# A change to a kernel

A Trainium2 kernel in raw Bass. Each change is traced through the code before it is run; then its result is given, and at the end why.

## The inputs

From the reference program:

~~~python
D_MODEL = 1024
BATCH = 1
SEQ = 1024
DEPTH = 1
CHUNK = 64
NORM_EPS = 1e-6
HG_HEADS = 4
HG_DK = 128
HG_DV = 128
HG_KEY = HG_HEADS * HG_DK
HG_VAL = HG_HEADS * HG_DV
GLA_HEADS = 4
GLA_DK = 64
GLA_DV = 128
GLA_KEY = GLA_HEADS * GLA_DK
GLA_VAL = GLA_HEADS * GLA_DV
GLA_RANK = 16
GLA_TAU = 16.0
ML_HEADS = 4
ML_DK = 64
ML_DV = 128
ML_KEY = ML_HEADS * ML_DK
ML_VAL = ML_HEADS * ML_DV
CONV_K = 4
D_MIX = HG_VAL + GLA_VAL + ML_VAL
SEGMENTS = (
    ("hg_q", HG_KEY), ("hg_f", HG_KEY), ("hg_i", HG_VAL), ("hg_z", HG_VAL),
    ("gla_q", GLA_KEY), ("gla_k", GLA_KEY), ("gla_v", GLA_VAL), ("gla_a", GLA_RANK), ("gla_z", GLA_VAL),
    ("ml_q", ML_KEY), ("ml_k", ML_KEY), ("ml_v", ML_VAL), ("ml_i", ML_HEADS), ("ml_f", ML_HEADS),
    ("ml_o", ML_VAL), ("ml_z", ML_VAL),
)
N_IN = (3 * HG_KEY + HG_VAL) - HG_KEY + HG_VAL + (2 * GLA_KEY + 2 * GLA_VAL + GLA_RANK) + (2 * ML_KEY + 3 * ML_VAL + 2 * ML_HEADS)
_first_inputs = first_inputs
RET_HEADS = 4
def setup_inputs(seed=0):
    out = dict(first_inputs(seed))
    for name, value in second_inputs(seed + 1).items():
        if name != "x":
            out[name + "_2"] = value
    for name, value in third_inputs(seed + 2).items():
        if name != "x":
            out[name + "_3"] = value
    return out
def setup_inputs(seed=0):
    import zlib
    import numpy as np
    out = dict(_drawn_inputs(seed))
    spreads = {}
    factors = {}
    for name, (base, spread) in spreads.items():
        noise = np.random.default_rng([zlib.crc32(name.encode()), seed]).standard_normal(out[name].shape)
        drawn = base * np.exp(spread * noise) if base else spread * noise
        out[name] = jnp.asarray(drawn.astype(out[name].dtype))
    for name, factor in factors.items():
        out[name] = (out[name] * factor).astype(out[name].dtype)
    return out
~~~

## The kernel

This version passes the check below. Parts that the changes do not touch are left out, as marked.

~~~python
import itertools
from contextlib import ExitStack
import numpy as np
import concourse.bass as bass
from concourse import mybir
from concourse.alu_op_type import AluOpType as ALU
ACT = mybir.ActivationFunctionType
F32 = mybir.dt.float32
F32R = mybir.dt.float32r
U32 = mybir.dt.uint32
P = 128
T = 1024
# ... lines 13 to 34 left out
    def __init__(self, eng, sem, base=0):
        self.eng, self.sem, self.base, self.k = eng, sem, base, 0
# ... lines 37 to 71 left out
    def sb(self, name, shape, dt=F32):
        return aligned_tensor(self.nc, self.ctx, f"{self.name}_{name}", shape, dt, self.side)
    def sem(self, name):
        self.sems.append(self.nc.alloc_semaphore(f"{self.name}_{name}"))
        return self.sems[-1]
# ... lines 77 to 93 left out
    def __init__(self, core, st, g1, g2, x, parked, park, room=None):
        self.core, self.g1, self.g2, self.x, self.parked, self.park = core, g1, g2, x, parked, park
# ... lines 96 to 109 left out
        core = self.core
# ... lines 111 to 157 left out
class BorderScale(TokenScales):
    def __init__(self, core, st, g1, g2, x, parked, park, room=None):
        self.core, self.g1, self.g2, self.x, self.parked, self.park = core, g1, g2, x, parked, park
# ... lines 161 to 169 left out
        core = self.core
# ... lines 171 to 185 left out
        for half in range(2):
# ... lines 187 to 196 left out
    def begin(self, pe):
        pe.wait_ge(self.summed, KD)
        for half in range(2):
# ... lines 200 to 215 left out
        for half in range(2):
            act.wait_ge(self.totalled, half + 1)
            act.activation(s[half], s[half], ACT.Ln, bias=self.core.const(NORM_EPS ** 2)).then_inc(self.logged, 1)
        for half in range(2):
            act.wait_ge(self.logged, half + 1)
            act.activation(s[half], s[half], ACT.Exp, scale=-0.5)
def norm_behind_border(core, name, x, halves, stream, out, parked=None, loads=()):
# ... lines 223 to 288 left out
def norm_and_first_tile(core, name, x, halves, stream, out, parked=None, loads=(), park=None):
# ... lines 290 to 349 left out
        self.core, self.x, self.gain, self.diag, self.scale = core, x, gain, diag, pair(core, 2)
# ... lines 351 to 355 left out
        for half in range(2):
# ... lines 357 to 373 left out
        turned, kept, cleared, squared, rooted = (st.sem(n) for n in ("turned", "kept", "cleared", "squared", "rooted"))
# ... lines 375 to 423 left out
class Stream:
# ... lines 425 to 429 left out
        self.rounded, self.cut, self.done, self.passed = (st.sem(f"{name}_{n}") for n in ("rounded", "cut", "done", "passed"))
    def reads(self, y_hi, y_lo):
        self.y_hi, self.y_lo = y_hi, y_lo
# ... lines 433 to 470 left out
    def passes(self, s, halves, nk=KD, part=0, arriving=False):
        y_hi, y_lo = halves
        order = [(half, k) for half in range(2) for k in range(nk)]
        for half, k in sorted(order, key=lambda at: at[1]) if arriving else order:
# ... lines 475 to 495 left out
    def multiply_part(self, pe, out, k, part, halves, y_cut=None):
        nk = KD // 2
        for n, (half, ky, t, w, y, start, stop) in enumerate(
                self.passes(self.slot(k), halves, nk, part, y_cut is not None)):
# ... lines 500 to 506 left out
    def multiply_two(self, pe, out, k, u, per, begin, end, halves, kept, y_cut=None):
        todo = [(part, p) for part in range(2) for p in self.passes(self.slot(k), halves, KD // 2, part)]
        for n, (part, (half, ky, t, w, y, start, stop)) in enumerate(todo):
            if not begin <= n < end:
                continue
            if n == 0:
                pe.wait_ge(self.cut, u * per + (k + 1))
            if start:
                pe.wait_ge(kept[0], kept[1] + (2 * part + half))
            if y_cut is not None and (part, half) == (0, 0) and n % 3 == 0:
                pe.wait_ge(y_cut[0], y_cut[1] + ky + 1)
            ins = pe.matmul(out[:, t], w, y, start=start, stop=stop)
            if stop:
                ins.then_inc(self.done, 1)
    def multiply_and_leave(self, pe, out, k, halves, left):
        pe.wait_ge(self.cut, k + 1)
        for n, (half, ky, t, w, y, start, stop) in enumerate(self.passes(self.slot(k), halves, arriving=True)):
# ... lines 524 to 534 left out
    def multiply(self, pe, out, k, u=0, per=0, begin=0, end=48, free=None, y_cut=None, halves=None):
        arriving = y_cut is not None and (begin, end) == (0, 48)
        for n, (half, ky, t, w, y, start, stop) in enumerate(
# ... lines 538 to 544 left out
            if y_cut is not None and half == 0 and n % 3 == 0 or isinstance(y_cut, tuple) and len(y_cut) == 3 and n == 3:
                if isinstance(y_cut, tuple) and len(y_cut) == 3:
                    if ky == 0:
                        pe.wait_ge(y_cut[2], half + 1)
                    else:
                        pe.wait_ge(y_cut[ky % 2], (ky + 1) // 2)
                elif isinstance(y_cut, tuple):
                    pe.wait_ge(y_cut[ky % 2], ky // 2 + 1)
                else:
                    pe.wait_ge(y_cut, ky + 1)
            ins = pe.matmul(out[:, t], w, y, start=start, stop=stop)
            if stop:
                ins.then_inc(self.done, 2)
        return ins
class Fill:
    def __init__(self, core, st, stream, pair_n, base, before, kinds, places, ring=2):
        self.core, self.stream, self.out, self.slots = core, stream, pair(core, pair_n), 2 * ring
        self.n, self.first, self.per = len(kinds), base + before, before + len(kinds)
        self.kinds, self.places = kinds, places
        self.sb = st.sb("fill_out", [P, 2 * ring, 512])
        self.kept, self.passed = st.sem("fill_kept"), st.sem("fill_passed")
# ... lines 566 to 576 left out
    def begin(self, act):
        for s in self.stored:
            act.sem_inc(s, 16)
    def keep(self, act, u, n):
        i, half, s = n // 2, n % 2, n % self.slots
        (func, bias, *scale), (park, first, stride) = self.kinds[i], self.places[i]
        t = slice(half * 512, half * 512 + 512)
        act.wait_ge(self.stored[s], u * (32 * self.n // self.slots) + 16 * (n // self.slots + 1))
        wait_alone(act, self.stream.done, u * (4 * self.per) + (4 * (self.first + i) + 2 * half + 2), self.passed)
        kw = {} if bias is None else {"bias": self.core.col_at(bias[0], u * bias[2] + bias[1])}
        if scale:
            kw["scale"] = scale[0]
        act.activation(self.sb[:, s, :], self.out[:, t], func, **kw).then_inc(self.kept, 1)
        at = act.snap(u * (stride * P) + first * P)
        act.wait_ge(self.kept, u * (2 * self.n) + (n + 3))
        act.dma_start(park[bass.ds(at, P), t], self.sb[:, s, :]).then_inc(self.stored[s], 16)
# ... lines 593 to 595 left out
    def end(self, act, units):
        for s in range(self.slots):
            act.wait_ge(self.stored[s], units * (32 * self.n // self.slots) + 16)
def joined_and_output_projection(core, name, stream, base, y, gain_of_y, sums, halves, gates, first, others, mixed, back, gain,
# ... lines 600 to 604 left out
    with Stage(core.nc, name) as st:
        sg, first_other, second_other = (st.sb(n, [P, 2, T]) for n in ("sg", "rw", "sb"))
# ... lines 607 to 739 left out
        def _(act):
            for k in range(KD):
                act.activation(halves[0][:, k, :], y[:, k, :], ACT.Copy, scale=core.col(gain_of_y, k)).then_inc(y_rounded, 1)
# ... lines 743 to 746 left out
            for e in range(KD):
                act.wait_ge(loaded[e % 2], 48 * (e // 2) + 48)
                act.activation(sg[:, e % 2, :], sg[:, e % 2, :], ACT.Sigmoid).then_inc(g_ready, 1)
# ... lines 750 to 789 left out
        def _(dve):
            dve.tensor_tensor(acc, acc, sq[:, 1, :], ALU.add).then_inc(part_summed, 1)
            for k in range(KD):
                dve.wait_ge(y_rounded, k + 1)
                dve.scalar_tensor_tensor(halves[1][:, k, :], y[:, k, :], core.col(gain_of_y, k), halves[0][:, k, :],
                                         ALU.mult, ALU.subtract).then_inc(y_cut, 1)
# ... lines 796 to 811 left out
            for e in range(KD):
# ... lines 813 to 816 left out
                dve.tensor_tensor(sg[:, s, :], sg[:, s, :], scale, ALU.mult).then_inc(scaled, 1)
# ... lines 818 to 820 left out
                dve.wait_ge(stream.done, 4 * (base + e + 1))
                dve.tensor_tensor(sg[:, s, :], pair(core, s), sg[:, s, :], ALU.mult).then_inc(gated, 1)
                dve.wait_ge(joined, e + 1)
                dve.wait_ge(gated, e + 1)
                dve.tensor_tensor(mixed[:, e, :], first_other[:, s, :], sg[:, s, :], ALU.add).then_inc(added, 1)
# ... lines 826 to 852 left out
            for j, (half, e) in enumerate(steps):
# ... lines 854 to 861 left out
                dve.wait_ge(stream.done, done_at(j))
# ... lines 863 to 876 left out
class LowerBound:
# ... lines 878 to 882 left out
    def begin(self, dve):
# ... lines 884 to 894 left out
class Gates:
    H = 4
    def __init__(self, core, st, stream, w_a2, gl, rows_dram, room, scratch):
        self.core, self.stream, self.w_a2, self.gl, self.rows_dram = core, stream, w_a2, gl, rows_dram
# ... lines 899 to 919 left out
    def activate(self, act):
        core, step = self.core, Chain(act, self.act_step)
        act.wait_ge(self.stream.done, 4)
# ... lines 923 to 938 left out
    def read_out(self, dve, freed):
        core, gl, H = self.core, self.gl, self.H
        step = Chain(dve, self.dve_step)
        dve.wait_ge(self.stream.done, 4)
# ... lines 943 to 948 left out
        for n in range(2):
# ... lines 950 to 955 left out
            dve.sem_inc(freed[n][0], freed[n][1])
# ... lines 957 to 977 left out
def hg_branch(core, stream, d, gl, half_mask, fill_kinds, fill_places, parts, ahead, y, room):
    ahead, next_in, next_loaded = ahead
    units, order = 4, ["f", "q", "v", "z"]
    BEFORE_GATES = 30
    nt, NE, base = len(order), LEVELS + 1, 1
# ... lines 983 to 986 left out
    with Stage(core.nc, "hg") as st:
# ... lines 988 to 994 left out
        S = {n: st.sem(n) for n in (
            "mask_loaded", "evacuated", "unit_free", "qk_ready", "gate_ready", "log_ready", "expo_ready", "expd",
            "factors", "level_done", "att_kept", "att_whole", "v_turned", "v_kept", "keys_turned", "keys_kept", "update_done",
            "state_ready", "out_done", "squared", "mean_done", "rooted",
            "logged", "dve_step", "passed")}
        A, B = [pair(core, 0), pair(core, 1)], pair(core, 2)
# ... lines 1001 to 1004 left out
        def done(u, t):
# ... lines 1006 to 1093 left out
        def _(act):
# ... lines 1095 to 1097 left out
            with act.Fori(0, units) as u:
                act.wait_ge(stream.done, done(u, 0))
                act.activation(b[:, :], A[1], ACT.Sigmoid, bias=core.col_at("hg_f", u)).then_inc(S["evacuated"], 1)
                act.wait_ge(stream.done, done(u, 1))
# ... lines 1102 to 1104 left out
                for e in range(LEVELS):
                    act.wait_ge(S["expo_ready"], u * NE + (e + 1))
                    act.activation(ex[:, e % 2, :], ex[:, e % 2, :], ACT.Exp).then_inc(S["expd"], 1)
                    if e == 0:
                        act.wait_ge(stream.done, done(u, 2))
                        act.activation(vT[:, :], A[1], ACT.Identity, bias=core.col_at("hg_i", u)) \
                            .then_inc(S["evacuated"], 1)
                        act.wait_ge(stream.done, done(u, 3))
# ... lines 1113 to 1142 left out
        def _(dve):
# ... lines 1144 to 1158 left out
            def keep(n, u):
                wait_alone(dve, S["level_done"], u * (LEVELS + 1) + (n + 1), S["passed"])
                src, dst = chunks(A[n % 2][:, 0:NCH * 64]), chunks(near)
                mask = half_mask[:, n, :]
                if n == 0:
                    ins = dve.tensor_tensor(dst, src, mask.unsqueeze(1).to_broadcast([P, NCH, 64]), ALU.mult)
                else:
                    ins = dve.copy_predicated(dst, mask.bitcast(U32).unsqueeze(1).to_broadcast([P, NCH, 64]), src)
                ins.then_inc(S["att_kept"], 1)
                dve.wait_ge(S["att_kept"], u * LEVELS + (n + 1))
            def unit(u):
# ... lines 1170 to 1175 left out
                dve.sem_inc(S["qk_ready"], 1)
# ... lines 1177 to 1219 left out
def gla_branch(core, stream, base, source, gl, half_mask, fill_kinds, fill_places, parts, ahead, y, gates):
    units, nsub, NE = 2, 2, LEVELS + 1
# ... lines 1222 to 1225 left out
    with Stage(core.nc, "gla", clears_itself=True) as st:
# ... lines 1227 to 1234 left out
        S = {n: st.sem(n) for n in (
            "unit_free", "qk_ready", "expo_ready", "expd", "factors", "level_done", "att_kept", "att_whole", "pe_passed", "v_turned", "v_kept",
            "keys_turned", "keys_kept", "update_done", "state_ready", "out_done", "squared", "mean_done", "rooted",
            "logged", "dve_step", "passed", "rows_exped", "rows_stored")}
        A, B = [pair(core, 0), pair(core, 1)], pair(core, 2)
# ... lines 1240 to 1266 left out
        def _(pe):
            for u in range(units):
                begin, end = span["start"]
# ... lines 1270 to 1340 left out
        def _(act):
            fill.begin(act)
            act.sem_inc(fill.kept, 2)
# ... lines 1344 to 1383 left out
        def _(dve):
# ... lines 1385 to 1394 left out
            def keep(n, u):
                wait_alone(dve, S["level_done"], u * (LEVELS + 1) + (n + 1), S["passed"])
                mask = half_mask[:, n, :]
                for sub in range(nsub):
                    src = chunks(A[sub][:, n % 2 * 512:n % 2 * 512 + 512])
                    dst = chunks(near[:, sub * 512:sub * 512 + 512])
                    if n == 0:
                        ins = dve.tensor_tensor(dst, src, mask.unsqueeze(1).to_broadcast([P, NCH, 64]), ALU.mult)
                    else:
                        ins = dve.copy_predicated(dst, mask.bitcast(U32).unsqueeze(1).to_broadcast([P, NCH, 64]), src)
                ins.then_inc(S["att_kept"], 1)
                dve.wait_ge(S["att_kept"], u * LEVELS + (n + 1))
                if n == 0:
                    dve.memset(chunks(flat(att), nsub * NCH)[64:128, :, 0:64], 0.0)
# ... lines 1409 to 1458 left out
def mlstm_branch(core, stream, base, source, rows_dram, x_park, y, x, y_ml):
    units, nsub, H = 2, 2, 4
# ... lines 1461 to 1464 left out
    with Stage(core.nc, "ml") as st:
# ... lines 1466 to 1478 left out
        S = {n: st.sem(n) for n in (
            "y_rounded", "y_cut", "unit_free", "columns_turned", "columns_kept", "conv_done", "silu_done", "v_turned",
            "v_kept", "expo_ready", "expd", "prod_done", "att_ready", "keys_turned", "keys_kept", "update_done", "state_ready",
            "out_done", "gated", "den_read", "squared", "mean_done", "powered", "rooted", "diag_ready", "spread_done", "out_kept", "added",
            "dve_step")}
        kept_out = st.sb("kept_out", [P, 2, 512])
        A, B, F = [pair(core, 0), pair(core, 1)], pair(core, 2), pair(core, 3)
# ... lines 1486 to 1490 left out
        def _(sp):
# ... lines 1492 to 1514 left out
            for k in range(KD):
                sp.wait_ge(S["y_cut"], k + 1)
# ... lines 1517 to 1626 left out
        def _(act):
            def keep(u, n):
                i, half = u * tiles + n // 2, n % 2
                act.wait_ge(stream.done, 4 * (base + i) + 2 * (half + 1))
                if i:
                    act.wait_ge(S["added"], 2 * (i - 1) + half + 1)
                act.activation(kept_out[:, half, :], F[:, half * 512:half * 512 + 512], ACT.Copy).then_inc(S["out_kept"], 1)
            act.sem_inc(S["out_kept"], 2)
            for e in range(KD):
                act.activation(stream.y_hi[:, e, :], y[:, e, :], ACT.Copy).then_inc(S["y_rounded"], 1)
            for u in range(units):
# ... lines 1638 to 1654 left out
                for sub in range(nsub):
                    act.wait_ge(S["gated"], u * nsub + (sub + 1))
# ... lines 1657 to 1663 left out
        def _(dve):
            steps = 2 * 3 + nsub + nsub + 1 + (NCH - 2) + 4 + nsub
            dve.memset(pre[:, :, 0:3], 0.0).then_inc(S["unit_free"], 1)
            for e in range(KD):
                dve.wait_ge(S["y_rounded"], e + 1)
                dve.tensor_tensor(stream.y_lo[:, e, :], y[:, e, :], stream.y_hi[:, e, :], ALU.subtract).then_inc(S["y_cut"], 1)
            dve.wait_ge(S["unit_free"], 1)
            for u in range(units):
# ... lines 1672 to 1719 left out
                for sub in range(nsub):
                    dve.wait_ge(S["out_done"], u * nsub + (sub + 1))
                    dve.tensor_tensor(og[:, sub, :], og[:, sub, :], A[sub], ALU.mult).then_inc(S["gated"], 1)
# ... lines 1723 to 1747 left out
def narrow_projection(core, name, stream, base, y, dst, border, following):
    nk = KD // 2
    with Stage(core.nc, name) as st:
        y_rounded, y_cut, added = (st.sem(n) for n in ("y_rounded", "y_cut", "added"))
# ... lines 1752 to 1766 left out
        def _(pool):
            for n in range(1, KD // 2):
                stream.cut_tile(pool, base + n)
            pool.wait_ge(stream.done, 4 * (tiles - 1))
# ... lines 1771 to 1788 left out
        def _(act):
            for k in range(nk):
                act.activation(halves[0][:, k, :], y[:, k, :], ACT.Copy).then_inc(y_rounded, 1)
# ... lines 1792 to 1795 left out
        def _(dve):
            for k in range(nk):
                dve.wait_ge(y_rounded, k + 1)
                dve.tensor_tensor(halves[1][:, k, :], y[:, k, :], halves[0][:, k, :], ALU.subtract).then_inc(y_cut, 1)
            scales.gains(dve)
            for e in range(KD):
                if e:
                    scales.sum(dve, e - 1)
                if e == KD - 1:
                    scales.fold(dve)
                    for half in range(2):
                        t = slice(half * 512, half * 512 + 512)
                        dve.wait_ge(stream.done, 4 * base + 2 * e + half + 1)
# ... lines 1809 to 1811 left out
                dve.wait_ge(stream.done, 4 * base + 2 * (e + 1))
                dve.tensor_tensor(dst[:, e, :], out[e % 2], dst[:, e, :], ALU.add).then_inc(added, 1)
O1_TILE = 53
def block_1(core, d):
    AHEAD = 8
    with Stage(core.nc, "b1") as st:
        y_hi, y_lo = (st.sb(n, [P, KD, T], F32R) for n in ("hT_hi", "hT_lo"))
        stream = core.streams[0].reads(y_hi, y_lo)
# ... lines 1820 to 1871 left out
    for h, half, quarter in itertools.product(range(RH), range(2), range(4)):
# ... lines 1873 to 1888 left out
def retention_branch(core, stream, d):
    order = ["q0", "q1", "k0", "k1"] + ["v0", "v1", "v2", "v3"] * 2 + ["g0", "g1", "g2", "g3"]
    nt, kept, units, NV = len(order), len(order) - 4, RH, RDV // P
    with Stage(core.nc, "ret") as st:
# ... lines 1893 to 1902 left out
        S = {n: st.sem(n) for n in (
            "tables", "evacuated", "roped", "prod_done", "att_ready", "q_decayed",
            "keys_turned", "keys_kept", "update_done", "r_ready", "out_done", "o_kept", "v_centred",
            "squared", "added", "var_done", "rooted", "o_ready", "stored", "dve_step", "passed")}
        A, B = pair(core, 0), [pair(core, 2), pair(core, 3)]
# ... lines 1908 to 1984 left out
        def _(act):
            fill.begin(act)
            act.sem_inc(fill.kept, 2)
            act.sem_inc(S["stored"], 16 * NV)
            with act.Fori(0, units) as u:
                for t, what in enumerate(order):
                    src, n = B[t % 2], int(what[1])
                    if what[0] == "v":
                        if n == 3:
                            half = (t - 4) // 4
                            for two in range(2):
                                act.wait_ge(stream.done, u * (4 * tiles) + (4 * t + 2 + 2 * two))
# ... lines 1997 to 2001 left out
                    act.wait_ge(stream.done, u * (4 * tiles) + (4 * t + 4))
# ... lines 2003 to 2080 left out
FIRST_TAPS = 2
# ... lines 2082 to 2091 left out
def convolution_and_projections(core, stream, first_tile, uT, conv_park, o_dram, gates, mixed, x_park, gain, border, following):
# ... lines 2093 to 2097 left out
    with Stage(core.nc, "conv") as st:
# ... lines 2099 to 2108 left out
        sg = part(6, 2)
# ... lines 2110 to 2115 left out
        (evacuated, gate_stored, padded, multiplied, begun, taken, conv_done, h_left, o_rounded, o_cut, o_left, o_rounded_2,
         o_cut_2, o_left_2, gated, added) = (
             st.sem(n) for n in ("evacuated", "gate_stored", "padded", "multiplied", "begun", "taken", "conv_done", "h_left",
                                 "o_rounded", "o_cut", "o_left", "o_rounded_2", "o_cut_2", "o_left_2", "gated", "added"))
# ... lines 2120 to 2129 left out
        y_hi, y_lo = stream.y_hi, stream.y_lo
# ... lines 2131 to 2138 left out
        def _(sp):
            def load_gate(j):
# ... lines 2141 to 2143 left out
                sp.dma_start(sg[:, j % 2, :], gates[row * P:(row + 1) * P, :]).then_inc(g_loaded[j % 2], 16)
# ... lines 2145 to 2203 left out
        def _(pool):
# ... lines 2205 to 2213 left out
            pool.wait_ge(stream.done, 4 * (out + KD - 1))
            following.cut_tile(pool, 0)
        @block.tensor
        def _(pe):
# ... lines 2218 to 2228 left out
            stream.multiply_and_leave(pe, bank(tiles - 1), first_tile + tiles - 1, (y_hi, y_lo), h_left)
            for e in range(KD - 1):
# ... lines 2231 to 2234 left out
                stream.multiply(pe, bank(e), o_tile + e, y_cut=o_cut if e == 0 else None)
            pe.wait_ge(added, KD - 4)
            stream.multiply_and_leave(pe, bank(KD - 1), o_tile + KD - 1, (y_hi, y_lo), o_left)
# ... lines 2238 to 2240 left out
            for e in range(3):
                pe.wait_ge(added, KD - 1 + e)
                stream.multiply(pe, pair(core, e % 2), o_tile_2 + e, y_cut=o_cut_2 if e == 0 else None)
            pe.wait_ge(conv_done, KD)
            add_means(KD - 1, KD).then_inc(mean_done, 1)
            for e in range(3, KD - 1):
                pe.wait_ge(added, KD + e - 1)
                if e == 5:
                    stream.multiply(pe, pair(core, 1), o_tile_2 + e, end=24)
# ... lines 2250 to 2256 left out
                    stream.multiply(pe, pair(core, 1), o_tile_2 + e, begin=24)
# ... lines 2258 to 2260 left out
            stream.multiply_and_leave(pe, pair(core, 1), o_tile_2 + KD - 1, (y_hi, y_lo), o_left_2)
            for e in range(KD - 1):
                pe.wait_ge(added, 2 * KD + e - 1)
                stream.multiply(pe, pair(core, e % 2), conv + e, y_cut=u_cut if e == 0 else None)
# ... lines 2265 to 2267 left out
            stream.multiply_and_leave(pe, pair(core, 1), conv + KD - 1, (y_hi, y_lo), u_left)
            for e in range(KD):
# ... lines 2270 to 2273 left out
                if e < KD - 1:
                    stream.multiply(pe, pair(core, e % 2), out + e, y_cut=mixed_cut if e == 0 else None)
            stream.multiply(pe, pair(core, 1), out + KD - 1, end=36)
            scales.begin(pe)
# ... lines 2278 to 2280 left out
            stream.multiply(pe, pair(core, 1), out + KD - 1, begin=36)
# ... lines 2282 to 2285 left out
        def _(act):
# ... lines 2287 to 2293 left out
            def round_o(k):
                act.wait_ge(o_loaded[k], 16)
                act.activation(y_hi[:, k, :], mixed[:, k, :], ACT.Copy).then_inc(o_rounded, 1)
            for u in range(KD):
                for t, (dst, fn) in enumerate(((sig, ACT.Sigmoid), (val, ACT.Copy), (silu, ACT.Silu))):
# ... lines 2299 to 2303 left out
                    act.wait_ge(stream.done, 4 * (first_tile + n + 1))
# ... lines 2305 to 2320 left out
            for k in range(KD):
# ... lines 2322 to 2324 left out
                else:
                    act.wait_ge(stream.done, 4 * o_tile_2)
                act.activation(y_hi[:, k, :], stage[k % 5], ACT.Copy).then_inc(o_rounded_2, 1)
# ... lines 2328 to 2344 left out
            for k in range(KD):
# ... lines 2346 to 2348 left out
                else:
                    act.wait_ge(stream.done, 4 * conv)
                act.activation(y_hi[:, k, :], uT[:, k, :], ACT.Copy).then_inc(u_rounded, 1)
            for k in range(KD):
# ... lines 2353 to 2355 left out
                act.activation(y_hi[:, k, :], mixed[:, k, :], ACT.Copy).then_inc(mixed_rounded, 1)
# ... lines 2357 to 2360 left out
        def _(dve):
            taps_per = CW - FIRST_TAPS
            def take_taps(first, last):
                for u in range(KD):
                    begin, end = max(first - u * taps_per, 0) + FIRST_TAPS, min(last - u * taps_per, taps_per) + FIRST_TAPS
                    if begin >= end:
                        continue
                    if begin == FIRST_TAPS:
                        dve.wait_ge(begun, FIRST_TAPS * (u + 1))
                    convolve(core, dve, pads[:, u % ring, :], sums(u), u, taken, u * (taps_per + 1), begin, end)
                    if end == CW:
                        dve.sem_inc(conv_done, 1)
# ... lines 2373 to 2377 left out
            def add(j):
                s, k = j % 2, j % KD
                dve.wait_ge(g_loaded[s], 16 * (j // 2) + 16)
                dve.wait_ge(stream.done, 4 * (o_tile + j + 1))
                if j < KD:
                    dve.tensor_tensor(mixed[:, k, :], of_tile(j), sg[:, s, :], ALU.mult).then_inc(added, 1)
                else:
                    dve.tensor_tensor(sg[:, s, :], of_tile(j), sg[:, s, :], ALU.mult).then_inc(gated, 1)
                    dve.wait_ge(gated, j - KD + 1)
                    dve.tensor_tensor(mixed[:, k, :], mixed[:, k, :], sg[:, s, :], ALU.add).then_inc(added, 1)
            def cut_o(k):
                dve.wait_ge(o_rounded, k + 1)
                dve.tensor_tensor(y_lo[:, k, :], mixed[:, k, :], y_hi[:, k, :], ALU.subtract).then_inc(o_cut, 1)
            def cut_o_2(k):
                dve.wait_ge(o_rounded_2, k + 1)
                dve.tensor_tensor(y_lo[:, k, :], stage[k % 5], y_hi[:, k, :], ALU.subtract).then_inc(o_cut_2, 1)
            def cut_conv(k):
                dve.wait_ge(u_rounded, k + 1)
                dve.tensor_tensor(y_lo[:, k, :], uT[:, k, :], y_hi[:, k, :], ALU.subtract).then_inc(u_cut, 1)
            def cut_mixed(k):
                dve.wait_ge(mixed_rounded, k + 1)
                dve.tensor_tensor(y_lo[:, k, :], mixed[:, k, :], y_hi[:, k, :], ALU.subtract).then_inc(mixed_cut, 1)
# ... lines 2400 to 2468 left out
            for e in range(KD):
                if e:
                    scales.sum(dve, e - 1)
                if e == KD - 1:
                    scales.fold(dve)
                    for half in range(2):
                        t = slice(half * 512, half * 512 + 512)
                        dve.wait_ge(stream.done, 4 * (out + e) + 2 * half + 2)
# ... lines 2477 to 2479 left out
                dve.wait_ge(stream.done, 4 * (out + e + 1))
# ... lines 2481 to 2484 left out
        stream = core.streams[1].reads(*halves)
# ... lines 2486 to 2502 left out
    rw, sb = [tile("lo", 0)], []
# ... lines 2504 to 2523 left out
    rw, sb, ssd = (in_tiles(i["w_in_3"][0], t) for t in tile_order_3())
# ... lines 2525 to 2535 left out
def stick_breaking_branch(core, stream, base, y, shared, sb_park, xz_park, gate_park, y_park):
    units, nt, NB = 4, 4, NCH
# ... lines 2538 to 2540 left out
    with Stage(core.nc, "sb") as st:
# ... lines 2542 to 2545 left out
        soft, keep, later, att = (core.xT[:, n:n + 2, :] for n in (0, 2, 4, 6))
# ... lines 2547 to 2549 left out
        S = {n: st.sem(n) for n in (
            "unit_free", "v_turned", "v_kept", "z_done", "mag_ready", "softened", "keep_ready", "keep_rounded", "keep_cut",
            "later_added", "later_rounded", "later_cut", "minus_ready",
            "sum_done", "att_expd", "diag_ready", "out_done", "dve_step", "act_step", "passed")}
# ... lines 2554 to 2670 left out
        def _(act):
            fill.begin(act)
            act.sem_inc(fill.kept, 2)
# ... lines 2674 to 2676 left out
            with act.Fori(0, units) as u:
                step = Chain(act, S["act_step"], u * (NS + NB))
                kept = 0
                for m in range(NB):
# ... lines 2681 to 2690 left out
                    for sub in range(2):
                        act.wait_ge(S["keep_ready"], u * NS + (2 * m + sub + 1))
                        act.activation(keep_hi[:, sub, lo:T], keep[:, sub, lo:T], ACT.Copy).then_inc(S["keep_rounded"], 1)
# ... lines 2694 to 2696 left out
                    while 8 * kept + 8 <= at_sums[m]:
                        fill.keep(act, u, kept)
# ... lines 2699 to 2707 left out
                    while 8 * kept + 8 <= at_exp[m] + BEHIND_SUMS[m]:
                        fill.keep(act, u, kept)
                        kept += 1
                while kept < 2 * fill.n:
                    fill.keep(act, u, kept)
                    kept += 1
                step.ends(NS + NB)
            fill.end(act, units)
        @block.vector
        def _(dve):
            dve.memset(diag[:, :, :], 0.0).then_inc(S["unit_free"], 1)
            with dve.Fori(0, units) as u:
# ... lines 2720 to 2731 left out
                for m in range(NB):
# ... lines 2733 to 2742 left out
                    for sub in range(2):
                        dve.wait_ge(S["softened"], u * NS + (2 * m + sub + 1))
                        if sub:
                            ins = dve.tensor_tensor(keep[:, 1, lo:T], positive[:, lo:T], soft[:, 1, lo:T], ALU.add)
                        else:
                            ins = dve.scalar_tensor_tensor(keep[:, 0, lo:T], Z[0][:, lo:T], 0.0, soft[:, 0, lo:T], ALU.max, ALU.add)
                        step(ins)
                        dve.tensor_tensor(keep[:, sub, lo:lo + C], keep[:, sub, lo:lo + C], core.strict[:, :], ALU.mult) \
                            .then_inc(S["keep_ready"], 1)
                    for sub in range(2):
                        dve.wait_ge(S["keep_rounded"], u * NS + (2 * m + sub + 1))
                        dve.tensor_tensor(keep_lo[:, sub, lo:T], keep[:, sub, lo:T], keep_hi[:, sub, lo:T], ALU.subtract) \
                            .then_inc(S["keep_cut"], 1)
                    if m < NB - 1:
                        for sub in range(2):
                            if m:
                                dve.tensor_tensor(later[:, sub, lo + C:T], later[:, sub, lo + C:T], keep[:, sub, lo + C:T],
                                                  ALU.add)
                            dve.tensor_copy(later[:, sub, lo:lo + C], keep[:, sub, lo:lo + C]).then_inc(S["later_added"], 1)
# ... lines 2762 to 2767 left out
def ssd_gates(core, stream, base, rows_dram, cols, ct, btok, cb, decay_rows, room, xz_park, y_park, xs, o_hi):
    H = SSH
    with Stage(core.nc, "ssdgate") as st:
# ... lines 2771 to 2828 left out
        def _(act):
# ... lines 2830 to 2834 left out
            act.wait_ge(stream.done, 4 * (base + 2))
# ... lines 2836 to 2841 left out
            act.wait_ge(stream.done, 4 * (base + 3))
# ... lines 2843 to 2858 left out
        def _(dve):
# ... lines 2860 to 2862 left out
            dve.wait_ge(stream.done, 4 * (base + 1))
# ... lines 2864 to 2902 left out
def ssd_branch(core, stream, base, xz_park, rows_dram, cols, ct, btok, cb, decay_rows, xs, y_hi, y, sums, y_park, gate_park, out_park):
    units, H = 8, SSH
    colv = cols[:, :].rearrange("p (n c h) -> p n c h", n=3, c=NCH)
    with Stage(core.nc, "ssd") as st:
# ... lines 2907 to 2909 left out
        cdec = st.sb("cdec", [P, T])
        att = st.sb("att", [P, 2, 2, T])
        state = st.sb("state", [P, NCH, 64])
        (pre_set, out_free, conv_done, activated, clamped, expd, att_ready, x_turned, x_ready, update_done, state_ready, out_done,
         z_ready, unit_done, conv_step, dve_step) = (st.sem(n) for n in (
             "pre_set", "out_free", "conv_done", "activated", "clamped", "expd", "att_ready", "x_turned", "x_ready", "update_done",
# ... lines 2916 to 2922 stand in the diff
        acc, sq = raw[1][:, 0, :], raw[1][:, 1:3, :]
        squared, summed = st.sem("squared"), st.sem("summed")
        cdec_ready = st.sem("cdec_ready")
        loaded, z_loaded = ([st.sem(f"{n}{par}") for par in range(m)] for n, m in (("loaded", 2), ("z_loaded", units)))
        A, F, X, U = (pair(core, n) for n in range(4))
        heads = [slice(sub * 64, sub * 64 + 64) for sub in range(2)]
        def slot(u, e):
            return u % 2 * 2 + e
# ... lines 2931 to 2934 left out
        def _(sp):
# ... lines 2936 to 2939 left out
            def load_z(u):
                if u >= 4:
                    sp.wait_ge(y_cut, 4)
# ... lines 2943 to 2954 left out
            def load_gates(u, e):
# ... lines 2956 to 2958 left out
                sp.dma_start(sg[:, s, :], gate_park[at:at + P, :]).then_inc(g_loaded[s], 16)
            def store_part(u, e):
                s, at = slot(u, e), (u * 2 + e) * P
                sp.wait_ge(gated, 4 * u + 2 * e + 4)
                sp.dma_start(out_park[at:at + P, :], sg[:, s, :]).then_inc(stored[s], 16)
# ... lines 2964 to 3007 left out
        def _(pe):
            def turn(u):
                if u:
                    pe.wait_ge(activated, u)
                for c in range(NCH):
                    s = slice(c * C, c * C + C)
# ... lines 3014 to 3020 stand in the diff
                g = u // 4
                for c in range(NCH - 1):
                    for h in heads:
                        ins = pe.matmul(U[h, c * 64:c * 64 + 64], btok[:, c, g * 64:g * 64 + 64], xend[:, c, h],
                                        start=True, stop=True)
                ins.then_inc(update_done, 1)
# ... lines 3027 to 3052 left out
        def _(act):
# ... lines 3054 to 3064 left out
                                         bias=colv[:, 0, c, u * 2 + sub:u * 2 + sub + 1])
                ins.then_inc(clamped, 1)
            def decays(u):
                act.wait_ge(clamped, 2 * u + 2)
                for sub in range(2):
                    a = att[:, u % 2, sub, :]
                    act.activation(a, a, ACT.Exp, scale=-1.0).then_inc(expd, 1)
            def round_y():
# ... lines 3073 to 3113 stand in the diff
                    square(e)
        @block.vector
        def _(dve):
            step = Chain(dve, dve_step)
            def convolve(u):
                x, taps = xs[:, u % 2, :], Chain(dve, conv_step, 3 * (u - 1))
                dve.wait_ge(loaded[u % 2], 16 * ((u - 1) // 2) + 16)
# ... lines 3121 to 3148 left out
                for c in range(1, NCH - 1):
                    ins = dve.scalar_tensor_tensor(state[:, c + 1, :], state[:, c, :], erep[:, c * C + C - 1:c * C + C],
                                                   U[:, c * 64:c * 64 + 64], ALU.mult, ALU.add)
                    if c < NCH - 2:
                        step(ins)
                ins.then_inc(state_ready, 1)
# ... lines 3155 to 3163 stand in the diff
                        dve.wait_ge(y_rounded, k + 1)
                    dve.tensor_tensor(y_lo[:, k, :], raw[b][:, k, :], y_hi[:, k, :], ALU.subtract).then_inc(y_cut, 1)
            def add_squares(u):
                for e in squares(u):
                    if e:
                        dve.wait_ge(squared, e + 1)
# ... lines 3170 to 3173 left out
            dve.sem_inc(out_free, 1)
# ... lines 3175 to 3202 left out
def rwkv_branch(core, stream, w_up, lo, F, shared, y_park, gate_park, sb_park):
    order = ["r", "k", "v", "g"]
    nt, units = 4, 4
    r, k, v, kk, b, lw, cum, bonus = (F[:, n, :] for n in range(8))
    NL = LEVELS - 1
    with Stage(core.nc, "rw") as st:
# ... lines 3209 to 3223 left out
        S = {n: st.sem(n) for n in (
            "up_loaded", "y_stored", "evacuated", "unit_free", "raw_free", "mixed", "silu_done", "low_done", "low_kept",
            "kk_raw", "kk_hi", "squared", "normed", "floored", "log_norm", "rooted", "bonus_raw", "bonus_hi", "bonus_in", "bonus_done", "cum_ready", "expd", "factors", "turned", "tok_ready",
            "prods", "x_kept", "at_ready", "kept", "ak_kept", "level_a", "y_done", "y_kept", "xy_done", "x_ready", "xt_done", "xt_ready",
            "off_done", "off_kept", "g_done", "g_kept", "xo_ready", "w_done", "w_kept", "abr_done", "abr_kept",
            "u_done", "u_kept", "sa_done", "sa_ready", "m_done", "m_scaled", "m_ready", "out_done", "out_hi", "out_cut", "out_kept",
# ... lines 3230 to 3460 left out
        def _(act):
            def keep_full(u, begin, end):
                for n in range(begin // 8, end // 8):
                    fill.keep(act, u, n)
            fill.begin(act)
            act.sem_inc(fill.kept, 2)
            act.wait_ge(stream.done, 4)
# ... lines 3468 to 3470 left out
            with act.Fori(0, units) as u:
                for t in range(nt):
                    act.wait_ge(stream.done, u * (4 * per_unit) + 4 * (RW_UNIT + t + 1))
# ... lines 3474 to 3528 left out
            fill.end(act, units)
# ... lines 3530 to 3545 left out
        def _(dve):
# ... lines 3547 to 3557 left out
            dve.sem_inc(S["raw_free"], 1)
            dve.sem_inc(S["y_stored"], 16)
            per = 4 + 1 + 1 + 2 + 7 + 1 + 1 + 2
            with dve.Fori(0, units) as u:
                step = Chain(dve, S["dve_step"], u * per)
                for t, (dst, what) in enumerate(((r, "r"), (k, "k"), (v, "v"), (yo, "g"))):
# ... lines 3564 to 3570 left out
                    dve.sem_inc(S["raw_free"], 1)
# ... lines 3572 to 3633 left out
                dve.sem_inc(S["sa_ready"], 1)
# ... lines 3635 to 3670 left out
def block_3(core, d):
    nc = core.nc
    with Stage(nc, "b3") as st:
# ... lines 3674 to 3703 left out
        with Stage(nc, "y3", side="right") as st_y:
# ... lines 3705 to 3708 left out
            halves = [st_y.sb(n, [P, KD, T], F32R) for n in ("y_hi", "y_lo")]
# ... lines 3710 to 3801 left out
def build(nc, d, out, index, blocks=(1, 2, 3)):
# ... lines 3803 to 3805 left out
    with ExitStack() as ctx:
# ... lines 3807 to 3809 left out
        core.xT = ctx.enter_context(nc.sbuf_tensor("xT", [P, KD, T], F32))
# ... lines 3811 to 3849 left out
~~~

## The check

Each version is built for the chip and then run in the instruction-level simulator with its race detector on. The run must end, and the outputs must be finite and agree with the reference within bounds. A version can fail by a data race, a semaphore race, a deadlock, NaN or inf, wrong values, a read of memory that it has not written, or a refusal by the build. The simulator fills memory that was never written with NaN and refuses most reads of bytes that still belong to an earlier tile.

## Change 1, to the kernel above

~~~diff
--- before.py
+++ after.py
@@ -2916,7 +2916,7 @@
              "state_ready", "out_done", "z_ready", "unit_done", "conv_step", "dve_step"))
         y_lo = st.sb("o_lo", [P, 4, T], F32R)
         raw = (y[:, 4:8, :], sums)
-        sg, ev = st.sb("sg", [P, 4, T]), st.sb("ev", [P, 2, 512])
+        sg = st.sb("sg", [P, 4, T])
         y_loaded = st.sem("sb_loaded")
         y_rounded, y_cut, kept, gated = (st.sem(n) for n in ("y_rounded", "y_cut", "kept", "gated"))
         g_loaded, stored = ([st.sem(f"{n}{s}") for s in range(4)] for n in ("g_loaded", "stored"))
@@ -3014,7 +3014,7 @@
                     ins = pe.transpose(X[:, s], xs[:, u % 2, s], core.ident[:, :])
                 ins.then_inc(x_turned, 1)
             def fill(u, begin, end):
-                stream.multiply_two(pe, F, base + u, 0, 0, begin, end, (y_hi, y_lo), (kept, 4 * u + 1),
+                stream.multiply_two(pe, F, base + u, 0, 0, begin, end, (y_hi, y_lo), (gated, 4 * u + 1),
                                     y_cut=(y_cut, u) if u % 4 == 0 else None)
             def update(u):
                 pe.wait_ge(x_ready, u + 1)
@@ -3073,41 +3073,28 @@
                 act.wait_ge(y_loaded, 64)
                 for k in range(4):
                     act.activation(y_hi[:, k, :], raw[1][:, k, :], ACT.Copy).then_inc(y_rounded, 1)
-            def keep(u, n):
-                half = n % 2
-                act.wait_ge(gated, 4 * u + n + 1)
-                act.wait_ge(stream.done, 4 * (base + u) + n + 1)
-                act.activation(ev[:, half, :], F[:, half * 512:half * 512 + 512], ACT.Copy).then_inc(kept, 1)
             def square(e):
                 act.wait_ge(y_cut, 8)
                 act.wait_ge(unit_done, e + 1)
                 if e >= 3:
                     act.wait_ge(summed, e - 2)
                 act.activation(sq[:, e % 2, :] if e else acc, y[:, e, :], ACT.Square).then_inc(squared, 1)
-            act.sem_inc(kept, 2)
             act.sem_inc(gated, 2)
             for sub in range(2):
                 clamp(0, sub)
             decays(0)
             for u in range(units):
-                if u == 0:
-                    keep(u, 0)
                 if u + 1 < units:
                     clamp(u + 1, 0)
                 stream.round_tile(act, base + stream.RING - 1 + u)
-                if u:
-                    keep(u, 0)
                 if u + 1 < units:
                     clamp(u + 1, 1)
-                keep(u, 1)
                 if u + 1 < units:
                     decays(u + 1)
-                keep(u, 2)
                 if u + 1 < units:
                     silu(u + 1)
                 act.wait_ge(z_loaded[u], 16)
                 act.activation(y[:, u, :], y[:, u, :], ACT.Silu).then_inc(z_ready, 1)
-                keep(u, 3)
                 if u == 3:
                     round_y()
                 for e in squares(u):
@@ -3155,9 +3142,9 @@
             def gate(u, n):
                 s, half = slot(u, n // 2), n % 2
                 t = slice(half * 512, half * 512 + 512)
-                dve.wait_ge(kept, 4 * u + n + 3)
+                dve.wait_ge(stream.done, 4 * (base + u) + n + 1)
                 dve.wait_ge(g_loaded[s], 16 * (u // 2) + 16)
-                dve.tensor_tensor(sg[:, s, t], sg[:, s, t], ev[:, half, :], ALU.mult).then_inc(gated, 1)
+                dve.tensor_tensor(sg[:, s, t], F[:, t], sg[:, s, t], ALU.mult).then_inc(gated, 1)
             def cut_branch(b):
                 for k in range(4):
                     if b:
~~~

### Trace

1. The diff, in order.
 - Allocation: `ev` ([P, 2, 512], 4096 bytes per partition) goes away; `sg` keeps its shape. The name `kept` is still allocated.
 - `fill`: the start gate passed to `multiply_two` changes from `(kept, 4 * u + 1)` to `(gated, 4 * u + 1)`.
 - ACT: `keep(u, n)` is removed with its two waits (`gated`, `stream.done`), its PSUM read of `F` and its increment of `kept`. `act.sem_inc(kept, 2)` goes; `act.sem_inc(gated, 2)` stays. The five calls of `keep` in the unit loop go.
 - DVE `gate`: the wait on `kept` becomes `stream.done >= 4*(base+u)+n+1`, and the product reads `F[:, t]` (PSUM) with `sg[:, s, t]`.

2. Are the operands of the new product legal? `dve.tensor_tensor(sg[:, s, t], F[:, t], sg[:, s, t], ALU.mult)` has one PSUM input and one SBUF input, output in SBUF, all fp32. The Trainium skill's PSUM page allows VectorE one PSUM tensor input. `F` is `pair(core, 1)`, 1024 fp32 wide, and `t` is one 512-wide half, 2 KiB. Legal.

3. Does the producer count match? `multiply_two` issues 2 parts × 2 halves × 4 ky × 3 passes = 48 matmuls, with a stop every 12 and `then_inc(self.done, 1)`. Group n = 2*part + half ends with done = 4*(base+u)+n+1. `gate(u, n)` waits for exactly that and reads half n % 2. For u=0: base*4+1 to +4. For u=7, n=3: 4*base+32. The read of fresh data is ordered.

4. Is each half of `F` free before it is overwritten? Group G = 4u+n waits for `gated >= G+1`. ACT supplies 2, and each gate adds 1, so G-1 gates must be done, numbers 0 to G-2. G=0 needs 1 and G=1 needs 2, both met by ACT's 2. G=2 needs 3, hence gate 0, which read half 0. G=14 needs 15, hence gates 0 to 12. G=31 needs 32, hence gates 0 to 29. The last reader of the same half is G-2, so PE never overwrites a half still being read. The concurrent pair is one half written and the other read, in different banks, provided `pair` starts on a bank.

5. Could the two sources of `gated` confuse a wait? DVE's first increment needs `stream.done` from group 0, and PE starts group 0 only after `gated >= 1`, which only ACT's increment can supply. ACT's increment therefore precedes every DVE increment. `store_part` waits for `4*u+2*e+4`: for u=0, e=0 that is 4 = 2 + gates 0 and 1, both halves of slot 0. No ambiguous increment appears here.

6. Does dropping `ev` shorten the run-ahead enough to deadlock? Formerly group G needed keep G-2, which needed gate G-4; now it needs gate G-2. Whether a DVE gate stands behind something that PE produces after that fill chunk depends on PE lines 3027 to 3052 and DVE lines 3175 to 3202, which are left out. The shown lines contain no cycle; this stays an open risk.

7. Which waits left ACT with `keep`? For each unit ACT waited until `stream.done` reached 4*(base+u)+1 through +4. `round_tile(act, base + stream.RING - 1 + u)` writes the ring; its body is left out, so its own wait for a freed slot cannot be judged, though `Stream` owns a `passed` semaphore of the sort that `wait_alone` uses on `done`.

8. What follows `keep(3, 3)` in the old order? `keep(u, 3)` came directly before `if u == 3: round_y()`. Its wait was `stream.done >= 4*(base+3)+4`, meaning every group of tiles base to base+3 had finished. `round_y` is shown whole: `act.wait_ge(y_loaded, 64)`, then four `act.activation(y_hi[:, k, :], raw[1][:, k, :], ACT.Copy)`. It overwrites `y_hi`.

9. Who reads `y_hi` at that time? `fill(3, ...)` passes `(y_hi, y_lo)` and reads ky = 0 to 3 in each of its four groups. The next `y_cut` wait in `fill` is at u=4, for values 5 to 8, so unit 3 uses the first branch's content and unit 4 the second. Overwriting `y_hi` before group 15 has finished is a write over live operands of PE.

10. Does another wait close this? Within `round_y` only `y_loaded` remains, which counts loads into `raw[1]` (`sums`), not reads of `y_hi`. Ahead of it at u=3 stand `clamp(4, 0)`, `round_tile(base+RING+2)`, `clamp(4, 1)`, `decays(4)`, `silu(4)` and `z_loaded[3]`. `decays` waits for ACT's own `clamped`. `z_loaded[3]` is a DMA count; `load_z(3)` skips the `y_cut` wait since u < 4. A ring slot for tile base+RING+2 requires at most that tile base+2 is finished, which is 4*(base+3), four short of what is needed.

11. Can `silu(4)` imply the end of fill 3? If it waits for DVE's convolution of unit 4, the old kernel already settles the order: `keep(3, 3)` came after `silu(4)` on ACT, and gate(3, 3) needed that keep, so the convolution could not have stood behind gate(3, 3) on DVE. It therefore carries no proof that gate 15 has run. The clamps depend on PE products of unit 2; where those stand is left out, but the old interleaving, with three keeps of unit 3 after both clamps, suggests those products are issued before the fill ends.

12. Timing at that point: group 14 needs gate(3, 0) and group 15 needs `gated >= 16`, gate(3, 1), both on DVE. ACT is now relieved of four evacuations per unit and no longer tied to them. It can reach `round_y` while PE is still in group 14 or 15, or before them. ACT and PE are independent queues, so nothing but a semaphore could order them.

13. Remaining places. `cut_branch(1)` waits for `y_rounded` and writes `y_lo` on DVE; if it follows gate(3, 3) there, DVE's new wait on `stream.done` protects `y_lo`, but not `y_hi`, which ACT writes first. `square(e)` keeps its own waits. The unused `kept` is harmless, and space shrinks.

14. Weighing: the handoff of `F` is sound. The fault that the printed lines support is the lost order between PE's reads of `y_hi` in `fill(3)` and ACT's writes in `round_y`. A deadlock from the shorter run-ahead is possible but unproven; wrong values would follow only behind the race. The forecast is a data race on `y_hi`.

Verdict before the run: it fails with a data race (chance of passing: 14 in 100).

### Result

The version failed with a data race.

~~~text
RaceCondition: Single-core race (core 0)
WRITE(ssdo_o_hi) without proper synchronization with prior op READ(ssdo_o_hi) which is PE instruction #19035, but this WRITE is only synchronized with PE instructions through #19024.
Prior Instruction I-22304 :  PE Matmult out=[dt.float32@ps_set+1024:[[4096, 128], [1, 512]]] in=[dt.float32r@ssdo_o_hi_set:[[4096, 128], [1, 512]], dt.float32r@w_lo_set+512:[[2048, 128], [1, 128]]] start_tensor_calc=False stop_tensor_calc=False tile_size=(128, 128) tile_position=(0, 0) 
Current Instruction I-22963 : ACT Activation wait:S[ssd_sb_loaded]>=64 out=[dt.float32r@ssdo_o_hi_set:[[4096, 128], [1, 1024]]] in=[dt.float32@y3_sums_set:[[4096, 128], [1, 1024]], 0, 1, 0] func=ActivationFunctionType.Copy  update:S[ssd_y_rounded]++1
~~~

## Trying a fix

Steps 8 to 10 found this fault: `round_y` is the `Activation` I-22963, waiting only for `ssd_sb_loaded` >= 64. Its write of `ssdo_o_hi` conflicts with the read by matmul I-18... in `fill`, PE #19035, while ACT is ordered only through PE #19024. `round_y` needs the lost `stream.done` wait.

~~~diff
--- before.py
+++ after.py
@@ -3072,4 +3072,5 @@
             def round_y():
                 act.wait_ge(y_loaded, 64)
+                act.wait_ge(stream.done, 4 * (base + 4))
                 for k in range(4):
                     act.activation(y_hi[:, k, :], raw[1][:, k, :], ACT.Copy).then_inc(y_rounded, 1)
~~~

The count 4 * (base + 4) covers all groups of `fill(3)`, so `y_hi` is free; `y_rounded` passes that order to `cut_branch(1)` and `y_lo`. The old `keep(3, 3)` waited for the same count here, so a new deadlock is unlikely, and tile base+4 cannot start before `y_cut`. Another order lost with `keep`, in left-out lines, is the remaining risk. A pass is likely. Chance of passing: 83 in 100.

The patched version passed the check.

The run confirms that the added wait ends the race on `y_hi`; the patched version was not run on a chip. It cures the fault and keeps the whole change. It gives up only ACT's freedom to enter `round_y` before `fill(3)` ends. One identifier is false: the cause's "matmul I-18..." should be I-22304, PE #19035. The try left open whether another order was lost in left-out lines; the check reports none.

## Why change 1 failed

The rule is that a write over a matmul's moving operand must wait for that matmul's completion. Before the change, the wait on `stream.done` in `keep(3, 3)` supplied this order, because it stood just before `round_y()` on ACT's queue. A wait on `stream.done` is a true completion signal: `then_inc` sits on the closing matmul of each group, and the Trainium skill's TensorE page says that matmuls complete in program order.

A chip could compute wrong values (not run): the skill describes the engines as independent streams ordered only by semaphores, so PE could multiply second-branch values into first-branch products.

The trace in hindsight. The forecast before the first run was right, by the right cause. Steps 8 to 10 decided it, and the patched version restores the count that step 8 names. The recount agrees: 48 matmuls in four groups of 12, `gated >= G+1`, and gates 0 to G-2.

Step 10's account of the ring slot rested on the unprinted body of `round_tile`, and step 11's placing of the PE products and the convolution on left-out lines. Step 6 left a deadlock open; the patched version keeps the same `gated` handoff and ends in the simulator, which settles that doubt for the check. The direct PSUM read of `F` passes there too.

To carry over. When an evacuation step is removed from an engine's queue, list its waits and check every later write on that engine, including writes to the matmul operands: a wait meant for the PSUM result may also be what kept a moving operand from being overwritten.
